# Layer norm tail: the last mean correction of the final two residual tiles moves from VectorE to GpSimd, through an SBUF copy made by ScalarE

A Trainium2 kernel in raw Bass, reviewed for correctness before it was run.

## The reference

~~~python
import jax
import jax.numpy as jnp
from jax import lax
import numpy as np
D_MODEL = 1024
BATCH = 1
SEQ = 512
DEPTH = 2
DEC_BATCH = 8
DEC_SEQ = 8
PAST_LEN = 512
PAGE_SIZE = 128
HEAD_DIM = 64
N_ATTN_HEADS = 8
D_ATTN = N_ATTN_HEADS * HEAD_DIM
D_CONV = D_MODEL - D_ATTN
D_MIX = D_ATTN + D_CONV
D_IN = 3 * D_ATTN + 2 * D_CONV
CONV_WIDTH = 31
CONV_HIST = CONV_WIDTH - 1
DIL_PAIRS = ((128, 1), (512, 4), (2048, 16))
WINDOW_MAX = max(w for w, _ in DIL_PAIRS)
QBLOCK = 128
ROT_DIM = HEAD_DIM // 4
ROPE_THETA = 500000.0
D_FF = -(-8 * D_MODEL // (3 * 256)) * 256
DN_ALPHA = (2 * DEPTH) ** 0.25
DN_BETA = (8 * DEPTH) ** -0.25
LN_EPS = 1e-5
NEG_INF = -1e30
kernel_name = 'hymba_dilated_conformer_decoder_step'
def _layernorm(x, g, b):
    xf = x.astype(jnp.float32)
    mu = jnp.mean(xf, axis=-1, keepdims=True)
    var = jnp.mean(jnp.square(xf - mu), axis=-1, keepdims=True)
    y = (xf - mu) * lax.rsqrt(var + LN_EPS)
    return (y * g.astype(jnp.float32) + b.astype(jnp.float32)).astype(x.dtype)
def _rmsnorm(x, g):
    xf = x.astype(jnp.float32)
    y = xf * lax.rsqrt(jnp.mean(jnp.square(xf), axis=-1, keepdims=True) + LN_EPS)
    return (y * g.astype(jnp.float32)).astype(x.dtype)
def _rope(x, pos):
    half = ROT_DIM // 2
    inv_freq = jnp.power(ROPE_THETA, -jnp.arange(half, dtype=jnp.float32) * 2.0 / ROT_DIM)
    ang = pos.astype(jnp.float32)[:, None] * inv_freq[None, :]
    cos = jnp.cos(ang)[None, :, None, :]
    sin = jnp.sin(ang)[None, :, None, :]
    xf = x.astype(jnp.float32)
    x1 = xf[..., :half]
    x2 = xf[..., half:ROT_DIM]
    out = jnp.concatenate([x1 * cos - x2 * sin, x2 * cos + x1 * sin, xf[..., ROT_DIM:]], axis=-1)
    return out.astype(x.dtype)
def _band_attention(q, k, v, w_sub):
    n, l, h, dh = q.shape
    nb = -(-l // QBLOCK)
    lp = nb * QBLOCK
    pad = lp - l
    qb = jnp.pad(q, ((0, 0), (0, pad), (0, 0), (0, 0))).reshape(n, nb, QBLOCK, h, dh)
    def key_blocks(t):
        tp = jnp.pad(t, ((0, 0), (QBLOCK, pad), (0, 0), (0, 0))).reshape(n, nb + 1, QBLOCK, h, dh)
        return jnp.concatenate([tp[:, :-1], tp[:, 1:]], axis=2)
    kb = key_blocks(k)
    vb = key_blocks(v)
    s = jnp.einsum('nbqhd,nbkhd->nbhqk', qb, kb, preferred_element_type=jnp.float32)
    blk = jnp.arange(nb)[:, None, None] * QBLOCK
    qpos = blk + jnp.arange(QBLOCK)[None, :, None]
    kpos = blk - QBLOCK + jnp.arange(2 * QBLOCK)[None, None, :]
    mask = (kpos >= 0) & (kpos <= qpos) & (kpos >= qpos - w_sub)
    s = jnp.where(mask[None, :, None], s, NEG_INF)
    lse = jax.nn.logsumexp(s, axis=-1)
    p = jnp.exp(s - lse[..., None])
    o = jnp.einsum('nbhqk,nbkhd->nbqhd', p.astype(vb.dtype), vb, preferred_element_type=jnp.float32)
    o = o.reshape(n, lp, h, dh)[:, :l]
    lse = lse.transpose(0, 1, 3, 2).reshape(n, lp, h)[:, :l]
    return o, lse
def _merge_dilations(outs, lses):
    wts = jax.nn.softmax(jnp.stack(lses, axis=0), axis=0)
    return jnp.sum(wts[..., None] * jnp.stack(outs, axis=0), axis=0)
def _by_residue(t, dil):
    b, s, h, dh = t.shape
    return t.reshape(b, s // dil, dil, h, dh).transpose(0, 2, 1, 3, 4).reshape(b * dil, s // dil, h, dh)
def _dilated_attention_prompt(q, k, v):
    b, s, h, dh = q.shape
    outs, lses = [], []
    for window, dil in DIL_PAIRS:
        l = s // dil
        o, lse = _band_attention(_by_residue(q, dil), _by_residue(k, dil), _by_residue(v, dil), window // dil)
        outs.append(o.reshape(b, dil, l, h, dh).transpose(0, 2, 1, 3, 4).reshape(b, s, h, dh))
        lses.append(lse.reshape(b, dil, l, h).transpose(0, 2, 1, 3).reshape(b, s, h))
    return _merge_dilations(outs, lses)
def _dilated_attention_sample(q, k_all, v_all):
    b, t, h, dh = q.shape
    buf = k_all.shape[1] - t
    outs, lses = [], []
    for window, dil in DIL_PAIRS:
        n_keys = window // dil + 1
        idx = buf + jnp.arange(t)[:, None] - dil * jnp.arange(n_keys)[None, :]
        valid = idx >= 0
        idx = jnp.maximum(idx, 0)
        kg = k_all[:, idx]
        vg = v_all[:, idx]
        s = jnp.einsum('bthd,btjhd->bthj', q, kg, preferred_element_type=jnp.float32)
        s = jnp.where(valid[None, :, None, :], s, NEG_INF)
        lse = jax.nn.logsumexp(s, axis=-1)
        p = jnp.exp(s - lse[..., None])
        outs.append(jnp.einsum('bthj,btjhd->bthd', p.astype(vg.dtype), vg, preferred_element_type=jnp.float32))
        lses.append(lse)
    return _merge_dilations(outs, lses)
def _dwconv_causal(u_hist, conv_w, conv_b):
    y = lax.conv_general_dilated(u_hist, conv_w[:, None, :], window_strides=(1,), padding='VALID',
                                 dimension_numbers=('NWC', 'WIO', 'NWC'), feature_group_count=D_CONV)
    return y + conv_b
def _mixer(h, pos, w_in, conv_w, conv_b, conv_ln_g, conv_ln_b, beta_attn, beta_conv, w_out, kv_past, conv_past):
    b, l, _ = h.shape
    z = h @ w_in
    q, k, v, g = jnp.split(z, [D_ATTN, 2 * D_ATTN, 3 * D_ATTN], axis=-1)
    q = _rope(q.reshape(b, l, N_ATTN_HEADS, HEAD_DIM), pos) * (HEAD_DIM ** -0.5)
    k = _rope(k.reshape(b, l, N_ATTN_HEADS, HEAD_DIM), pos)
    v = v.reshape(b, l, N_ATTN_HEADS, HEAD_DIM)
    if kv_past is None:
        o = _dilated_attention_prompt(q, k, v)
    else:
        k_all = jnp.concatenate([kv_past[0], k], axis=1)
        v_all = jnp.concatenate([kv_past[1], v], axis=1)
        o = _dilated_attention_sample(q, k_all, v_all)
    o = o.astype(h.dtype).reshape(b, l, D_ATTN)
    ga, gb = jnp.split(g, 2, axis=-1)
    u = ga * jax.nn.sigmoid(gb)
    if conv_past is None:
        u_hist = jnp.pad(u, ((0, 0), (CONV_HIST, 0), (0, 0)))
    else:
        u_hist = jnp.concatenate([conv_past, u], axis=1)
    cz = jax.nn.silu(_layernorm(_dwconv_causal(u_hist, conv_w, conv_b), conv_ln_g, conv_ln_b))
    merged = jnp.concatenate([_rmsnorm(o, beta_attn), _rmsnorm(cz, beta_conv)], axis=-1) @ w_out
    return merged, k, v, u_hist[:, -CONV_HIST:]
def _forward(x, c, pos, past_k, past_v, past_conv, params):
    (w_in, conv_w, conv_b, conv_ln_g, conv_ln_b, beta_attn, beta_conv, w_out,
     ln1_g, ln1_b, w_gate, w_up, w_down, ln2_g, ln2_b, w_ada, b_ada) = params
    new_k, new_v, new_conv = [], [], []
    for i in range(DEPTH):
        mod = jax.nn.silu(c) @ w_ada[i] + b_ada[i]
        sh1, sc1, g1, sh2, sc2, g2 = jnp.split(mod[:, None, :], 6, axis=-1)
        h = x * (1 + sc1) + sh1
        if past_k is None:
            kv_past, conv_past = None, None
        else:
            kv_past, conv_past = (past_k[i], past_v[i]), past_conv[i]
        mix, k, v, conv_state = _mixer(h, pos, w_in[i], conv_w[i], conv_b[i], conv_ln_g[i], conv_ln_b[i],
                                       beta_attn[i], beta_conv[i], w_out[i], kv_past, conv_past)
        x = _layernorm(DN_ALPHA * x + g1 * mix, ln1_g[i], ln1_b[i])
        h = x * (1 + sc2) + sh2
        f = (jax.nn.silu(h @ w_gate[i]) * (h @ w_up[i])) @ w_down[i]
        x = _layernorm(DN_ALPHA * x + g2 * f, ln2_g[i], ln2_b[i])
        if past_k is None:
            keep = min(WINDOW_MAX, x.shape[1])
            k = k[:, -keep:]
            v = v[:, -keep:]
        new_k.append(k)
        new_v.append(v)
        new_conv.append(conv_state)
    return x, jnp.stack(new_k), jnp.stack(new_v), jnp.stack(new_conv)
def setup_inputs(seed: int = 0) -> dict:
    key = jax.random.key(seed)
    ks = jax.random.split(key, 26)
    f32 = jnp.float32
    def nrm(k, shape, scale):
        return jax.random.normal(k, shape, f32) * scale
    buf = min(WINDOW_MAX, PAST_LEN)
    col_scale = jnp.ones((D_IN,), f32).at[2 * D_ATTN:3 * D_ATTN].set(DN_BETA)
    return {
        'x_prompt': nrm(ks[0], (BATCH, SEQ, D_MODEL), 1.0),
        'x_sample': nrm(ks[1], (DEC_BATCH, DEC_SEQ, D_MODEL), 1.0),
        'cache_k': nrm(ks[2], (DEPTH, DEC_BATCH, buf, N_ATTN_HEADS, HEAD_DIM), 1.0),
        'cache_v': nrm(ks[3], (DEPTH, DEC_BATCH, buf, N_ATTN_HEADS, HEAD_DIM), 1.0),
        'state_conv': nrm(ks[4], (DEPTH, DEC_BATCH, CONV_HIST, D_CONV), 0.5),
        'c_prompt': nrm(ks[5], (BATCH, D_MODEL), 1.0),
        'c_sample': nrm(ks[6], (DEC_BATCH, D_MODEL), 1.0),
        'w_in': nrm(ks[7], (DEPTH, D_MODEL, D_IN), D_MODEL ** -0.5) * col_scale,
        'conv_w': nrm(ks[8], (DEPTH, CONV_WIDTH, D_CONV), CONV_WIDTH ** -0.5),
        'conv_b': nrm(ks[9], (DEPTH, D_CONV), 0.02),
        'conv_ln_g': 1.0 + nrm(ks[10], (DEPTH, D_CONV), 0.05),
        'conv_ln_b': nrm(ks[11], (DEPTH, D_CONV), 0.02),
        'beta_attn': 1.0 + nrm(ks[12], (DEPTH, D_ATTN), 0.05),
        'beta_conv': 1.0 + nrm(ks[13], (DEPTH, D_CONV), 0.05),
        'w_out': nrm(ks[14], (DEPTH, D_MIX, D_MODEL), D_MIX ** -0.5 * DN_BETA),
        'ln1_g': 1.0 + nrm(ks[15], (DEPTH, D_MODEL), 0.05),
        'ln1_b': nrm(ks[16], (DEPTH, D_MODEL), 0.02),
        'w_gate': nrm(ks[17], (DEPTH, D_MODEL, D_FF), D_MODEL ** -0.5),
        'w_up': nrm(ks[18], (DEPTH, D_MODEL, D_FF), D_MODEL ** -0.5),
        'w_down': nrm(ks[19], (DEPTH, D_FF, D_MODEL), D_FF ** -0.5 * DN_BETA),
        'ln2_g': 1.0 + nrm(ks[20], (DEPTH, D_MODEL), 0.05),
        'ln2_b': nrm(ks[21], (DEPTH, D_MODEL), 0.02),
        'w_ada': nrm(ks[22], (DEPTH, D_MODEL, 6 * D_MODEL), 0.5 * D_MODEL ** -0.5),
        'b_ada': nrm(ks[23], (DEPTH, 6 * D_MODEL), 0.02),
    }
def reference(x_prompt, x_sample, cache_k, cache_v, state_conv, c_prompt, c_sample, w_in, conv_w, conv_b,
              conv_ln_g, conv_ln_b, beta_attn, beta_conv, w_out, ln1_g, ln1_b, w_gate, w_up, w_down,
              ln2_g, ln2_b, w_ada, b_ada):
    params = (w_in, conv_w, conv_b, conv_ln_g, conv_ln_b, beta_attn, beta_conv, w_out,
              ln1_g, ln1_b, w_gate, w_up, w_down, ln2_g, ln2_b, w_ada, b_ada)
    pos_prompt = jnp.arange(x_prompt.shape[1])
    pos_sample = PAST_LEN + jnp.arange(x_sample.shape[1])
    y_prompt, k_p, v_p, conv_p = _forward(x_prompt, c_prompt, pos_prompt, None, None, None, params)
    y_sample, k_s, v_s, conv_s = _forward(x_sample, c_sample, pos_sample, cache_k, cache_v, state_conv, params)
    return (y_prompt, y_sample, k_p, v_p, conv_p, k_s, v_s, conv_s)
_drawn_inputs = setup_inputs
def setup_inputs(seed=0):
    import zlib
    import numpy as np
    out = dict(_drawn_inputs(seed))
    spreads = {}
    factors = {'conv_b': 8.0, 'conv_ln_g': 8.0, 'conv_ln_b': 31.539, 'beta_attn': 8.0, 'beta_conv': 8.0}
    for name, (base, spread) in spreads.items():
        noise = np.random.default_rng([zlib.crc32(name.encode()), seed]).standard_normal(out[name].shape)
        drawn = base * np.exp(spread * noise) if base else spread * noise
        out[name] = jnp.asarray(drawn.astype(out[name].dtype))
    for name, factor in factors.items():
        out[name] = (out[name] * factor).astype(out[name].dtype)
    return out
~~~

## The kernel before

This version passed the check below.

Parts that the change does not touch are left out, as marked.

~~~python
from contextlib import ExitStack
import numpy as np
import concourse.bass as bass
from concourse import mybir
F32 = mybir.dt.float32
F32R = mybir.dt.float32r
ACT = mybir.ActivationFunctionType
ALU = mybir.AluOpType
P = 128
D = 1024
DEPTH = 2
SEQ = 512
NB, NT = 8, 8
NS = NB * NT
T = SEQ + NS
H = T // 2
HP_ = SEQ - H
KT = D // P
HD = 64
NH = 8
DA = NH * HD
CT = DA // P
FF = 2816
FT = FF // P
CW = 31
HIST = CW - 1
PAST = 512
NVEC = CT * CW + 5 * CT + 4 * KT
EPS = 1e-5
ALPHA = (2 * DEPTH) ** 0.25
SCALE = HD ** -0.5
NEG = -1e30
BEHIND = ((), (), (0,), (1,), (2, 3), (4, 5), (6,), (7,))
HF = KT
MOST = 3.0e38
M_ORDER = [*range(4, 8), *range(4)]
QB = SEQ // P
UNIT = KT * P
NR, NW = 2, 3
N_IN, N_OUT, N_GU = 2 * CT + 3 * CT, KT, 2 * FT
DN_K = (8, 8, 6)
N_DN = KT * len(DN_K)
OUT0 = N_IN
GU0 = OUT0 + N_OUT
DN0 = GU0 + N_GU
UL = DN0 + N_DN
QKV0 = 2 * CT
Z_IN = 0
Z_OUT = Z_IN + N_IN // 2
Z_GU = Z_OUT + N_OUT // 2
Z_DN = Z_GU + N_GU // 2
ZL = Z_DN + KT // 2
PLAIN = 2
FAST = FT - PLAIN
Q = 7
QW = KT // 2 * P
SLOTS = 2 * NW
GP = GU0 + 2 * PLAIN
PIECES = GP + Q * FAST + N_DN
POS_DN = 2 * (GP + (Q * FAST + 1) // 2)
POS_LAYER = POS_DN + 2 * N_DN
P1, P6, P7, P5, P2, P4, P3 = range(Q)
FAST_BANK = (0, 1, 2, 3, 0, 2, 3)
T2, T3, T1, T4 = range(4)
T_OF = {P6: T2, P7: T3, P5: T1, P4: T4}
def piece(l, u):
    l, u = l + u // UL, u % UL
    return l * PIECES + (u if u < GP else u - DN0 + GP + Q * FAST)
def quarter(l, i, j):
    return l * PIECES + GP + Q * (i - PLAIN) + j
START = [l * POS_LAYER + n for l in range(DEPTH)
         for n in [*range(0, 2 * GP, 2), *range(2 * GP, 2 * GP + Q * FAST), *range(POS_DN, POS_LAYER, 2)]]
def freed(n, size):
    return sum(s <= START[n] + size - 1 - SLOTS for s in START)
# ... lines 75 to 85 left out
NC_ = NB + 1
GW = 32
NG = P // GW
SECTIONS = 6 * DEPTH
QUAD = NG * 512
QUADS = 4 * SECTIONS
FIRST = 8
SH1, SC1, G1, SH2, SC2, G2 = range(6)
MOD_AT = [None, None, 0, 1, 2, 3, 4, 5, 0, 1, 2, 6]
ADA_BANK = (7, 7, 5, 7, 5, 7)
IN_QUADS = {8: 2, 9: 3, 10: 4, 11: 5, 12: 6, 13: 7, 14: 8, 15: 9}
OUT_QUADS = {16: (22, 3), 17: (22, 7), 18: (23, 3), 19: (23, 7), 20: (24, 3), 21: (24, 7), 22: (25, 3), 23: (25, 7)}
GU_QUAD0 = 24
DN_QUAD0 = GU_QUAD0 + FT
V_CW = 0
V_CB = V_CW + CT * CW
V_CG = V_CB + CT
V_CLB = V_CG + CT
V_BA = V_CLB + CT
V_BC = V_BA + CT
V_G1 = V_BC + CT
V_B1 = V_G1 + KT
V_G2 = V_B1 + KT
V_B2 = V_G2 + KT
E_OFF = [P * (q * (q + 1) // 2) for q in range(QB)]
E_ALL = P * QB * (QB + 1) // 2
PT_OFF = [0]
for _k in range(QB - 1):
    PT_OFF.append(PT_OFF[-1] + (QB - _k) * P)
SWAP = [i + 8 if i < 8 else i - 8 if i < 16 else i for i in range(32)]
KM = 5
CENTRED = ((0, 3), (3, 5), (5, 6), (6, 7), (7, 8))
NCEN = len(CENTRED)
TW, TG = 96, 6
PER = dict(h_f=2 * KT, hs_f=2 * KT, h_hi=2 * KT, h_lo=2 * KT, x_hat=2 * KT, ln_done=2 * KT,
           rope_done=2 * CT, vt_ps=2 * CT, vnat_ready=2 * CT, q_zero=1, qz_ready=2 * CT,
           s_ps=2 * QB * CT, s_free=2 * QB * CT, exp_ready=2 * QB * CT, rden_ready=CT, es_ready=2 * QB * CT,
           pt_ps=2 * QB * CT, pt_ready=2 * QB * CT, o_ps=CT, o_free=CT,
           ss_ps=CT, nms_ready=CT, exps_ready=CT, rdens_ready=CT, pts_ps=CT, pts_ready=2 * CT, os_ps=CT, os_ready=CT,
           ost_ps=CT, o_done=2 * CT, hist=16, hist_zero=1,
           conv_done=CT, c_sum=1, c_mean=1, c_cent=CT, c_sq=CT, c_rows=1, c_rows_sb=1, c_var=1, c_sd=1, c_rcol=1, c_spread=1,
           c_norm=CT, cz=CT, z_sq=CT, z_rows=1, z_rows_sb=1, p_sq=1, t_sq=1, o_rows=1, o_rows_sb=1, m_var=1, m_sd=1, m_rcol=1,
           m_spread=2, rstdc_sb=1, m_f=CT, m_hi=2 * CT, m_lo=2 * CT,
           ln_sum=4, ln_mean=2, ln_cent=2 * NCEN, ln_acc=2, ln_sq=2 * NCEN, ln_rows=2, ln_rows_sb=2, ln_rest=2,
           ln_cols=2, ln_var=2, ln_sd=2, ln_rcol=2, ln_rstd=4, a_f=FAST, a_hi=FT, a_lo=FT,
           t_f=4, t_hi=4, t_lo=4, w_sum=3 * FAST, first_out=FAST, read_out=4 * FAST, gate_two=FAST, vec_used=1)
class Steps:
    def __init__(self, eng, sem):
        self.eng, self.sem, self.n = eng, sem, 0
    def of(self, ins):
        ins.then_inc(self.sem, 1)
        self.n += 1
        return self.n
    def wait(self, n):
        if n:
            self.eng.wait_ge(self.sem, n)
    def link(self, ins):
        self.wait(self.of(ins))
    def restart(self):
        if self.n:
            self.wait(self.n)
            self.eng.sem_clear(self.sem)
            self.n = 0
def need(eng, sem, n):
    if n > 0:
        eng.wait_ge(sem, n)
def trunk(nc, xT, cT, ba_d, w_ada, w_mix, w_dn, kc_d, vc_d, st_d, vec_d, rope_d, eye_d, mp_d, msc_d, msn_d,
          y_d, k_d, v_d, cp_d, cs_d):
    with ExitStack() as ctx:
        def sb(name, shape, dt=F32, where=ctx):
            return where.enter_context(nc.sbuf_tensor("sb_" + name, shape, dt))
        s = {}
        for name in list(PER) + ["first_consts", "consts", "c_ready", "c_zero", "vec_in", "ada_used", "ada_sb",
                                 "ada_t", "ada_out", "mod_ready", "hi_ready", "lo_ready", "w_used", "dve_steps", "pool_steps",
                                 "k_st", "v_st", "cv_st", "y_st"]:
            s[name] = ctx.enter_context(nc.semaphore(name))
        w_in = [ctx.enter_context(nc.semaphore(f"w_in{j}")) for j in range(2 * NR)]
        z_free = [ctx.enter_context(nc.semaphore(f"z_free{j}")) for j in range(2)]
        x_in = [ctx.enter_context(nc.semaphore(f"x_in{j}")) for j in range(2)]
        big_in = [ctx.enter_context(nc.semaphore(f"big_in{j}")) for j in range(FIRST)]
        r_in = [ctx.enter_context(nc.semaphore(f"r_in{j}")) for j in range(2)]
        ca_in = [ctx.enter_context(nc.semaphore(f"ca_in{j}")) for j in range(2)]
        cb_in = [ctx.enter_context(nc.semaphore(f"cb_in{j}")) for j in range(2)]
# ... lines 169 to 209 left out
        with ExitStack() as a:
# ... lines 211 to 234 left out
            E = sb("E", [P, 2, E_ALL], where=a)
# ... lines 236 to 238 left out
            PT = sb("PT", [P, 2, E_ALL], where=a)
# ... lines 240 to 266 left out
        SQ, MEAN, ACC = (sq_x, sq_h), (mean_x, mean_h), (acc_x, acc_h)
        ps = ctx.enter_context(nc.psum_tensor("ps", [P, 8, 512], F32))
        A_AT = [(k + FT - 4 * (KT // 2)) % FT for k in range(FT)]
        raws = [w_raw[:, 0], w_raw[:, 1], w_two[:, 0], w_two[:, 1]]
        sel = eye[:].rearrange("p (g c) -> p g c", g=NG)[:, :, 0:NC_]
        Z = [ps[:, 0:2, 0:H], ps[:, 2:4, 0:H]]
        C_SUM, C_STAT, O_STAT = ps[:, 2:4, 0:H], ps[:, 6:8, 0:H], ps[:, 4:6, 0:H]
        C_COLS, M_COLS = ps[0:TW, 6, H + 32:H + 32 + TG], ps[0:TW, 4, H + 32:H + 32 + 2 * TG]
        MEAN_PS, REST_PS = ps[:, 6:8, 512 - H:512], ps[:, 6:8, 0:H]
        ROWS_PS = RSTD_PS = ps[:, 4:6, 0:H]
        COLS_PS = ps[0:TW, 5, H + 32:H + 32 + 2 * TG]
        var_col, sd_col, rstd_col = (cols[0:TW, j] for j in range(3))
        c_sd_col, c_rstd_col, ratio_col = (ccols[0:TW, j] for j in range(3))
        m_sd_col, m_rstd_col = (ccols[0:TW, j:j + 2].rearrange("p c j -> p (c j)") for j in (3, 5))
        def halves(t):
            return t.rearrange("p (h n) -> p h n", h=2)
        def by_seq(t):
# ... lines 284 to 315 left out
        def made(eng, l, i):
            if i < PLAIN:
                eng.wait_ge(z_free[1], z_taken(l, Z_GU, i))
            else:
                eng.wait_ge(s["a_f"], fast(l, i) + 1)
        def part_of(t):
            return {T1: hf[:, 0:KT // 2, 0:H], T3: hf[:, 0:KT // 2, H:T], T2: hf[:, KT // 2:KT, H:T], T4: hf[:, KT // 2:KT, 0:H]}[t]
# ... lines 323 to 326 left out
        QK_BANKS = [(4, 5)] * CT
        TS_BANKS = [(4, 7), (2, 3), (2, 3), (2, 3)]
        PV_BANK = [4, 0, 0, 0]
        OT_AT = [(4, 2 * P), (1, 0), (1, 0), (1, 0)]
        VT_BANKS = [(6, 5), (6, 5), (6, 5), (0, 1)]
# ... lines 332 to 431 left out
        def x_ready(eng, l, q, kt):
# ... lines 433 to 435 left out
            else:
                eng.wait_ge(s["x_hat"], (2 * l + q - 1) * KT + kt + 1)
        @block.gpsimd
        def _(pool):
            st = Steps(pool, s["pool_steps"])
            def modulate(l, q):
                for kt in range(KT):
                    hs, xs = by_seq(hf[:, kt % HF, SEQ:T]), by_seq(x[:, kt, SEQ:T])
                    x_ready(pool, l, q, kt)
                    st.link(nc.gpsimd.tensor_tensor(hs, xs, h_mul[:, kt, 1:].unsqueeze(2).to_broadcast([P, NB, NT]), ALU.mult))
                    nc.gpsimd.tensor_tensor(hs, hs, h_add[:, kt, 1:].unsqueeze(2).to_broadcast([P, NB, NT]), ALU.add)\
                        .then_inc(s["hs_f"], 1)
                st.restart()
            def spread_queries(l, p):
                pool.wait_ge(s["rope_done"], nth(l, "rope_done", 2 * p))
                pool.wait_ge(s["q_zero"], l + 1)
                for e in range(2):
                    own = Qz[e * HD:(e + 1) * HD, p, 0, e * NT:]
                    own = bass.AP(own.tensor, own.offset, [list(own.ap[0]), [2 * GW, NB // 2], [GW + 2 * NT, 2], [1, NT]])
                    nc.gpsimd.tensor_copy(own, qk[e * HD:(e + 1) * HD, p, SEQ:T].rearrange("p (g b t) -> p g b t", g=NB // 2, b=2))\
                        .then_inc(s["qz_ready"], 1)
            for l in range(DEPTH):
                modulate(l, 0)
                pool.wait_ge(s["w_used"], piece(l, 0) + 1)
                nc.gpsimd.memset(uP[:, :, 0:HIST], 0.0).then_inc(s["hist_zero"], 1)
                nc.gpsimd.memset(Qz[:], 0.0).then_inc(s["q_zero"], 1)
                for p in range(CT):
                    spread_queries(l, p)
                for q, z0 in enumerate((Z_OUT, Z_DN)):
                    for m in range(1, KM):
                        pool.wait_ge(z_free[m % 2], z_taken(l, z0, m // 2))
                        st.wait(st.n)
                        st.of(nc.gpsimd.tensor_tensor(ACC[q][:], (x[:, 0] if m == 1 else ACC[q][:]), x[:, m], ALU.add))
                    st.restart()
                    pool.sem_inc(s["ln_acc"], 1)
                    if q == 0:
                        modulate(l, 1)
        @block.scalar
        def _(act):
            def split(l, u):
                l, u = l + u // UL, u % UL
                if l >= DEPTH:
                    return
                n = piece(l, u)
                act.wait_ge(w_in[RAW_OF[l, u]], landed_at[l, u])
                need(act, s["w_used"], freed(n, 2))
                nc.scalar.activation(w_hi[:, slot(n):slot(n) + 2, :], w_raw[:, u % 2, :].rearrange("p (h n) -> p h n", h=2), ACT.Copy)\
                    .then_inc(s["hi_ready"], 1)
            def split_quarter(l, i, j):
                n = quarter(l, i, j)
                if j in (P1, P2, P4):
                    u = GU0 + 2 * i + (j == P4)
                    act.wait_ge(w_in[RAW_OF[l, u]], landed_at[l, u])
                else:
                    act.wait_ge(s["w_sum"], 3 * fast(l, i) + {P7: 1, P5: 1, P6: 2, P3: 3}[j])
                need(act, s["w_used"], freed(n, 1))
                nc.scalar.activation(w_hi[:, slot(n)], quarter_source(i, j), ACT.Copy).then_inc(s["hi_ready"], 1)
            def token_sum_high(l, t, ready):
                act.wait_ge(s["t_f"], nth(l, "t_f", ready))
                nc.scalar.activation(tt[:, t, :, 0], part_of(t), ACT.Copy).then_inc(s["t_hi"], 1)
            def multiplied(l, i, j):
                act.wait_ge(s["w_used"], quarter(l, i, j) + 1)
            def a_high(l, k):
                made(act, l, k)
                if k % 4 == 0 and k <= 16:
                    multiplied(l, FT - 1, (P6, P7, P5, P4, P3)[k // 4])
                nc.scalar.activation(a_hi[:, A_AT[k]], af[:, k], ACT.Copy).then_inc(s["a_hi"], 1)
            def computed(l, u):
                act.wait_ge(s["w_used"], piece(l, u) + 1)
            def modulate(l, q):
                def scaled(kt):
                    x_ready(act, l, q, kt)
                    nc.scalar.activation(hf[:, kt % HF, 0:SEQ], x[:, kt, 0:SEQ], ACT.Identity, scale=h_mul[:, kt, 0:1],
                                         bias=h_add[:, kt, 0:1]).then_inc(s["h_f"], 1)
                def high(k):
                    act.wait_ge(s["h_f"], nth(l, "h_f", q * KT + k))
                    act.wait_ge(s["hs_f"], nth(l, "hs_f", q * KT + k))
                    nc.scalar.activation(h_hi[:, k, :], hf[:, k % HF, :], ACT.Copy).then_inc(s["h_hi"], 1)
                for kt in range(2):
                    scaled(kt)
                    high(kt)
                scaled(2)
                for kt in range(3, KT):
                    scaled(kt)
                    high(kt - 1)
                high(KT - 1)
            def restore(kt, g, b):
                nc.scalar.activation(x[:, kt, :], x[:, kt, :], ACT.Identity, scale=g[:, kt:kt + 1], bias=b[:, kt:kt + 1])\
                    .then_inc(s["ln_done"], 1)
            def squares(l, q, c):
                act.wait_ge(s["ln_cent"], nth(l, "ln_cent", NCEN * q + c))
                if c >= 3:
                    k = CENTRED[c][0]
                    act.wait_ge(z_free[k % 2], z_taken(l, (Z_OUT, Z_DN)[q], k // 2))
                part = slice(*CENTRED[c])
                nc.scalar.activation(SQ[q][:, part], x[:, part], ACT.Square).then_inc(s["ln_sq"], 1)
            def norm_first(l, q):
                act.wait_ge(s["ln_sum"], nth(l, "ln_sum", 2 * q))
                nc.scalar.activation(halves(MEAN[q][:]), MEAN_PS, ACT.Copy, scale=1.0 / (KM * P)).then_inc(s["ln_mean"], 1)
            def norm_last(l, q):
                squares(l, q, NCEN - 1)
                act.wait_ge(s["ln_rows"], nth(l, "ln_rows", q))
                nc.scalar.activation(halves(rows[0:3 * GW, :]), ROWS_PS[0:3 * GW], ACT.Copy).then_inc(s["ln_rows_sb"], 1)
                act.wait_ge(s["ln_sum"], nth(l, "ln_sum", 2 * q + 1))
                nc.scalar.activation(halves(rows[3 * GW:P, :]), REST_PS[3 * GW:P], ACT.Square, scale=1.0 / D).then_inc(s["ln_rest"], 1)
                act.wait_ge(s["ln_var"], nth(l, "ln_var", q))
                nc.scalar.activation(sd_col, var_col, ACT.Sqrt, bias=eps[0:TW]).then_inc(s["ln_sd"], 1)
            def ada_copy(k):
                act.wait_ge(s["ada_used"], KT * (k + 1))
                need(act, s["ada_t"], k)
                nc.scalar.activation(turn_buffer(k), ps[:, ADA_BANK[k], :], ACT.Copy).then_inc(s["ada_sb"], 1)
            def exps(l, p):
                for i in range(2 * QB):
                    q, e = divmod(i, 2)
                    c = q * 2 + e
                    act.wait_ge(s["s_free"], nth(l, "s_free", p * 2 * QB + i))
                    blk = E[:, e, E_OFF[q]:E_OFF[q] + (q + 1) * P]
                    nc.scalar.activation(blk, blk, ACT.Exp, bias=nm8[p % 2][:, c:c + 1], scale=-1.0,
                                         accum_out=den8[p % 2][:, c:c + 1]).then_inc(s["exp_ready"], 1)
            def shares(l, p, e):
                act.wait_ge(s["rden_ready"], nth(l, "rden_ready", p))
                for q in range(QB):
                    c = q * 2 + e
                    blk = E[:, e, E_OFF[q]:E_OFF[q] + (q + 1) * P]
                    nc.scalar.activation(blk, blk, ACT.Copy, scale=rden8[p % 2][:, c:c + 1]).then_inc(s["es_ready"], 1)
            def turned(l, p, j0, j1):
                need(act, s["o_ps"], l * CT + p)
                for j in range(j0, j1):
                    e, k = divmod(j, QB)
                    n = (QB - k) * P
                    act.wait_ge(s["pt_ps"], nth(l, "pt_ps", p * 2 * QB + j))
                    nc.scalar.activation(PT[:, e, PT_OFF[k]:PT_OFF[k] + n], ps[:, 6 + j % 2, 0:n], ACT.Copy).then_inc(s["pt_ready"], 1)
            def values_by_token(l, p):
                for j, rows in enumerate((P, NS)):
                    act.wait_ge(s["vt_ps"], nth(l, "vt_ps", 2 * p + j))
                    bank, cols = VT_BANKS[p][j], slice(p * P, (p + 1) * P)
                    if j == 0:
                        nc.scalar.activation(vnat[:, 0:QB, cols], ps[:, bank, :].rearrange("p (k n) -> p k n", k=QB), ACT.Copy)\
                            .then_inc(s["vnat_ready"], 1)
                    else:
                        nc.scalar.activation(vnat[0:rows, QB, cols], ps[0:rows, bank, 0:P], ACT.Copy).then_inc(s["vnat_ready"], 1)
            def outputs(l, p):
                act.wait_ge(s["o_ps"], nth(l, "o_ps", p))
                nc.scalar.activation(oT[:, p, 0:SEQ], ps[:, 7, :], ACT.Copy).then_inc(s["o_free"], 1)
            def sample_exps(l, p):
                act.wait_ge(s["nms_ready"], nth(l, "nms_ready", p))
                nc.scalar.activation(Es[:, 0:T], Es[:, 0:T], ACT.Exp, bias=mxs[p][:, 1:2], scale=-1.0, accum_out=dens[p])\
                    .then_inc(s["exps_ready"], 1)
            def sample_turned(l, p):
# ... lines 585 to 587 left out
                nc.scalar.activation(PTs[:, 0:QB, :], ps[:, b0, :].rearrange("p (k n) -> p k n", k=QB), ACT.Copy)\
                    .then_inc(s["pts_ready"], 1)
                nc.scalar.activation(PTs[0:NS, QB, :], ps[0:NS, b1, 0:P], ACT.Copy).then_inc(s["pts_ready"], 1)
            def sample_outputs(l, p):
                act.wait_ge(s["os_ps"], nth(l, "os_ps", p))
# ... lines 593 to 595 left out
            def sample_own(l, p):
                act.wait_ge(s["ost_ps"], nth(l, "ost_ps", p))
                bank, o = OT_AT[p]
                for e in range(2):
                    own = ps[e * HD:(e + 1) * HD, bank, o + e * NT:]
                    own = bass.AP(own.tensor, own.offset, [list(own.ap[0]), [GW, NB // 2], [P + 2 * NT, 2], [1, NT]])
                    nc.scalar.activation(oT[e * HD:(e + 1) * HD, p, SEQ:T].rearrange("p (g b t) -> p g b t", g=NB // 2, b=2), own,
                                         ACT.Copy).then_inc(s["o_done"], 1)
            act.wait_ge(s["first_consts"], 16 * len(first_consts))
            act.wait_ge(s["c_zero"], 1)
            nc.scalar.activation(c_in[:, :, 0:NC_], c_raw[:], ACT.Silu).then_inc(s["c_ready"], 1)
            ada_copy(0)
            for l in range(DEPTH):
# ... lines 609 to 615 left out
                for w in range(1, N_IN):
                    computed(l, w - 1)
                    if w - 1 < QKV0:
                        if w % 2:
                            need(act, z_free[1], z_taken(l, Z_IN, (w - 1) // 2 - 1))
                            nc.scalar.activation(halves(sg[:]), Z[0], ACT.Sigmoid).then_inc(z_free[0], 1)
                    else:
                        p, j = divmod(w - 1 - QKV0, 3)
# ... lines 624 to 626 left out
                        else:
                            dst = vT[:, p]
                        nc.scalar.activation(halves(dst), Z[(w - 1) % 2], ACT.Copy).then_inc(z_free[(w - 1) % 2], 1)
                    split(l, w + 2)
                    if 2 <= w <= 5:
# ... lines 632 to 664 left out
                computed(l, N_IN - 1)
                nc.scalar.activation(halves(vT[:, CT - 1]), Z[1], ACT.Copy).then_inc(z_free[1], 1)
                exps(l, 3)
                values_by_token(l, 3)
# ... lines 669 to 679 left out
                act.wait_ge(s["c_sum"], l + 1)
                nc.scalar.activation(halves(meanc[:]), C_SUM, ACT.Copy, scale=1.0 / DA).then_inc(s["c_mean"], 1)
                outputs(l, 3)
                for c in range(CT):
# ... lines 684 to 687 left out
                act.wait_ge(s["c_rows"], l + 1)
                nc.scalar.activation(halves(rowsc[:]), C_STAT, ACT.Copy).then_inc(s["c_rows_sb"], 1)
                sample_exps(l, 3)
                nc.scalar.preload_act_table(ACT.Sqrt)
                sample_outputs(l, 2)
                act.wait_ge(s["c_var"], l + 1)
                nc.scalar.activation(c_sd_col, C_COLS, ACT.Sqrt, scale=1.0 / (GW * DA), bias=eps[0:TW]).then_inc(s["c_sd"], 1)
                nc.scalar.preload_act_table(ACT.Silu)
                sample_own(l, 2)
# ... lines 697 to 714 left out
                act.wait_ge(s["o_rows"], l + 1)
                nc.scalar.activation(halves(rowso[:]), O_STAT, ACT.Copy).then_inc(s["o_rows_sb"], 1)
                act.wait_ge(s["z_rows"], l + 1)
                nc.scalar.activation(halves(rowsc[:]), C_STAT, ACT.Copy).then_inc(s["z_rows_sb"], 1)
                act.wait_ge(s["m_var"], l + 1)
                nc.scalar.activation(m_sd_col, M_COLS, ACT.Sqrt, scale=1.0 / (GW * DA), bias=eps[0:TW]).then_inc(s["m_sd"], 1)
                for n in range(CT, 2 * CT):
                    act.wait_ge(s["m_f"], nth(l, "m_f", n - CT))
                    nc.scalar.activation(h_hi[:, M_ORDER[n], :], mt[:, n % 2, :], ACT.Copy).then_inc(s["m_hi"], 1)
                act.wait_ge(s["m_spread"], 2 * l + 2)
                nc.scalar.activation(halves(rstdc[:]), C_STAT, ACT.Copy).then_inc(s["rstdc_sb"], 1)
                for m in range(KT - 1):
                    u = OUT0 + m
# ... lines 728 to 743 left out
                for i in range(PLAIN - 1):
                    u = GU0 + 2 * i
                    computed(l, u)
                    need(act, z_free[1], z_taken(l, Z_GU, i - 1))
                    nc.scalar.activation(halves(gate[:]), Z[0], ACT.Silu).then_inc(z_free[0], 1)
                    split(l, u + 3)
                    if i == 0:
# ... lines 751 to 762 left out
                need(act, z_free[1], z_taken(l, Z_GU, PLAIN - 2))
                nc.scalar.activation(halves(gate[:]), Z[0], ACT.Silu).then_inc(z_free[0], 1)
                for j in (P7, P5, P2, P4):
                    split_quarter(l, PLAIN, j)
                restore(PLAIN - 1, pend[:, 0], pend[:, 1])
                for i in range(PLAIN, FT):
                    more = i < FT - 1
                    multiplied(l, i, P1)
                    need(act, s["gate_two"], fast(l, i))
                    nc.scalar.activation(mid[:], ps[:, 0, 0:H], ACT.Copy).then_inc(s["first_out"], 1)
                    split_quarter(l, i, P3)
                    if more:
# ... lines 775 to 823 left out
        def _(dve):
# ... lines 825 to 850 left out
            def add_second(l, i):
                r = raw_pair(i)
                dve.wait_ge(s["w_sum"], 3 * fast(l, i) + 1)
                nc.vector.tensor_tensor(r[:, 2], sums[:, 1], r[:, 0], ALU.add).then_inc(s["w_sum"], 1)
            def add_third(l, i):
                r = raw_pair(i)
                dve.wait_ge(s["w_sum"], 3 * fast(l, i) + 2)
                if i > PLAIN:
                    dve.wait_ge(s["lo_ready"], quarter(l, i - 1, P3) + 1)
                nc.vector.tensor_tensor(sums[:, 2], r[:, 2], r[:, 1], ALU.add).then_inc(s["w_sum"], 1)
            def multiplied(l, i, j):
                dve.wait_ge(s["w_used"], quarter(l, i, j) + 1)
# ... lines 863 to 872 left out
            def plain_output(l, i):
                computed(l, GU0 + 2 * i + 1)
                dve.wait_ge(z_free[0], z_taken(l, Z_GU, i))
                nc.vector.tensor_tensor(halves(af[:, i]), Z[1], halves(gate[:]), ALU.mult).then_inc(z_free[1], 1)
            def a_low(l, k):
                dve.wait_ge(s["a_hi"], nth(l, "a_hi", k))
                nc.vector.tensor_tensor(a_lo[:, k], af[:, k], a_hi[:, A_AT[k]].bitcast(F32), ALU.subtract).then_inc(s["a_lo"], 1)
            def computed(l, u):
                dve.wait_ge(s["w_used"], piece(l, u) + 1)
            def affine(g, b, sc, sh):
# ... lines 883 to 885 left out
                st.link(nc.vector.tensor_tensor(h_add[:], h_add[:], sh, ALU.add))
            def modulate(l, q, ahead, scale=None):
                for kt in range(-2, KT + 1):
                    if kt > 0:
# ... lines 890 to 936 left out
            def mix_residual(m, g):
# ... lines 938 to 945 left out
                if m > KM:
                    dve.wait_ge(s["ln_cent"], nth(l, "ln_cent", m - 3))
                nc.vector.tensor_tensor(x[:, m, :], x[:, m, :], dst, ALU.add).then_inc(z_free[u], 1)
            def ffn_residual(m, g):
                u, hs = m % 2, by_seq(gate[:, 0:NS])
                st.wait(st.n)
                if m > KM:
                    dve.wait_ge(s["ln_cent"], nth(l, "ln_cent", NCEN + m - 3))
                st.of(nc.vector.tensor_tensor(hs, sample_part(u), g[:, m, 1:].unsqueeze(2).to_broadcast([P, NB, NT]), ALU.mult))
                for z, part in prompt_halves(u, m):
                    st.of(nc.vector.scalar_tensor_tensor(out=x[:, m, part], in0=z, scalar=g[:, m, 0:1], in1=x[:, m, part],
                                                         op0=ALU.mult, op1=ALU.add))
                st.wait(st.n - 2)
                xs = by_seq(x[:, m, SEQ:T])
                nc.vector.tensor_tensor(xs, xs, hs, ALU.add).then_inc(z_free[u], 1)
            def centre(l, q, c):
                part = slice(*CENTRED[c])
                n = part.stop - part.start
                nc.vector.tensor_tensor(x[:, part], x[:, part], MEAN[q][:].unsqueeze(1).to_broadcast([P, n, T]), ALU.subtract)\
                    .then_inc(s["ln_cent"], 1)
            def norm_first(l, q):
                dve.wait_ge(s["ln_mean"], nth(l, "ln_mean", q))
                for j in range(2):
                    dve.wait_ge(z_free[j], z_taken(l, (Z_OUT, Z_DN)[q], (KM - j) // 2))
                for c in range(NCEN):
                    centre(l, q, c)
            def take_rest(l, q, k):
                xk = halves(x[:, k, :])
                st.of(nc.vector.scalar_tensor_tensor(out=xk, in0=REST_PS, scalar=-1.0 / D, in1=xk, op0=ALU.mult, op1=ALU.add))
            def norm_last(l, q):
                for j in range(2):
                    dve.wait_ge(z_free[j], z_taken(l, (Z_OUT, Z_DN)[q], KT // 2 - 1))
                dve.wait_ge(s["ln_rest"], nth(l, "ln_rest", q))
                for k in range(2):
                    take_rest(l, q, k)
                dve.wait_ge(s["ln_cols"], nth(l, "ln_cols", q))
                nc.vector.tensor_reduce(var_col, COLS_PS.rearrange("p (c j) -> p j c", c=2), mybir.AxisListType.X, ALU.add)\
                    .then_inc(s["ln_var"], 1)
                dve.wait_ge(s["ln_sd"], nth(l, "ln_sd", q))
                nc.vector.reciprocal(rstd_col, sd_col).then_inc(s["ln_rcol"], 1)
                for k in range(2, 4):
                    take_rest(l, q, k)
            def normalise(l, q, k):
                if k > 4:
                    if k == KT - 1:
                        dve.wait_ge(s["ln_sq"], nth(l, "ln_sq", NCEN * q + NCEN - 1))
                    take_rest(l, q, k)
                st.wait(st.n)
                xk = halves(x[:, k, :])
                if k == 0:
                    dve.wait_ge(s["ln_rstd"], nth(l, "ln_rstd", 2 * q))
                    st.of(nc.vector.tensor_tensor(xk[:, 0], xk[:, 0], RSTD_PS[:, 0], ALU.mult))
                    take_rest(l, q, 4)
                    dve.wait_ge(s["ln_rstd"], nth(l, "ln_rstd", 2 * q + 1))
                    ins = nc.vector.tensor_tensor(xk[:, 1], xk[:, 1], RSTD_PS[:, 1], ALU.mult)
                    st.wait(st.n)
                else:
                    ins = nc.vector.tensor_tensor(xk, xk, RSTD_PS, ALU.mult)
                ins.then_inc(s["x_hat"], 1)
            def ada_bias(sec):
                dst = (h_add[:], h_mul[:])[sec] if sec < 2 else section(0, sec)
                part = ps[:, ADA_BANK[sec // 2], sec % 2 * KT * NC_:(sec % 2 + 1) * KT * NC_].rearrange("p (k c) -> p k c", k=KT)
                bias = b_ada[:, sec, :].unsqueeze(2).to_broadcast([P, KT, NC_])
                dve.wait_ge(s["ada_t"], sec // 2 + 1)
                if sec % 6 in (SC1, SC2):
                    ins = nc.vector.scalar_tensor_tensor(out=dst, in0=part, scalar=1.0, in1=bias, op0=ALU.add, op1=ALU.add)
                else:
                    ins = nc.vector.tensor_tensor(dst, part, bias, ALU.add)
                ins.then_inc(s["ada_out"], 1)
            def rotate(l, p, j):
                u = QKV0 + 3 * p + j
                dve.wait_ge(z_free[u % 2], z_taken(l, Z_IN, u // 2))
                need(dve, s["rope_done"], l * 2 * CT + 2 * p + j)
                st.of(nc.vector.stream_shuffle(zswap[:], zraw[:, j, :], SWAP))
                st.of(nc.vector.tensor_tensor(zcos[:], zraw[:, j, :], rope[:, 0, :], ALU.mult))
                st.wait(st.n - 1)
                st.link(nc.vector.tensor_tensor(zswap[:], zswap[:], rope[:, 1, :], ALU.mult))
                nc.vector.tensor_tensor(qk[:, j * CT + p, :], zcos[:], zswap[:], ALU.add).then_inc(s["rope_done"], 1)
            def maxima(l, p, between=(0, 0, 0, 0)):
                for q in range(QB):
                    w = (q + 1) * P
                    for e in range(2):
# ... lines 1028 to 1031 left out
                        nc.vector.tensor_tensor_reduce(E[:, e, E_OFF[q]:E_OFF[q] + w], ps[:, 4 + i % 3, 0:w], mp[:, SEQ - w:SEQ],
                                                       -SCALE, MOST, ALU.add, ALU.min, nm8[p % 2][:, i:i + 1]).then_inc(s["s_free"], 1)
                    conv_taps(between[q], CT)
            def denominators(l, p):
# ... lines 1036 to 1064 left out
            for l in range(DEPTH):
# ... lines 1066 to 1131 left out
                for c in range(CT):
                    nc.vector.tensor_tensor(halves(y[:, c, :]), halves(y[:, c, :]), C_STAT, ALU.mult).then_inc(s["c_norm"], 1)
                for c in range(CT):
                    k = M_ORDER[c]
# ... lines 1136 to 1205 left out
                for i in range(PLAIN, FT):
# ... lines 1207 to 1220 left out
                    made(dve, l, i - 1)
                    nc.vector.tensor_tensor(up[:, H:T], ps[:, 2, 0:H], mid[:], ALU.add).then_inc(s["read_out"], 1)
                    if more:
                        split_quarter(l, i + 1, P6)
# ... lines 1225 to 1239 left out
                    multiplied(l, i, P4)
                    nc.vector.tensor_tensor(up[:, 0:H], ps[:, 2, 0:H], mid[:], ALU.add).then_inc(s["read_out"], 1)
                    if more:
                        split_quarter(l, i + 1, P2)
# ... lines 1244 to 1253 left out
                    dve.wait_ge(s["gate_two"], c + 1)
                    nc.vector.tensor_tensor(af[:, i], up[:], gate[:], ALU.mult).then_inc(s["a_f"], 1)
                    if l == 0 and i in (9, 17):
                        for sec in range(2):
# ... lines 1258 to 1288 left out
        def _(pe):
# ... lines 1290 to 1360 left out
            def rest_sum(l, q, k):
                if k == KM:
                    pe.wait_ge(s["ln_mean"], nth(l, "ln_mean", q))
                    if l == q == 0:
                        pe.wait_ge(s["ada_out"], G2 + 1)
                pe.wait_ge(s["ln_cent"], nth(l, "ln_cent", NCEN * q + k - 3))
                pe.wait_ge(z_free[k % 2], z_taken(l, (Z_OUT, Z_DN)[q], k // 2))
                ins = column_sums(x, REST_PS, (k,), k == KM, k == KT - 1)
                if k == KT - 1:
                    ins.then_inc(s["ln_sum"], 1)
            def square_rows(l, q, c0, c1):
                for c in range(c0, c1):
                    pe.wait_ge(s["ln_sq"], nth(l, "ln_sq", NCEN * q + c))
                tiles = range(CENTRED[c0][0], CENTRED[c1 - 1][1])
                for k0 in range(tiles.start - tiles.start % 3, tiles.stop, 3):
# ... lines 1376 to 1382 left out
            def norm_last(l, q):
                rest_sum(l, q, KT - 1)
                pe.wait_ge(s["ln_rows_sb"], nth(l, "ln_rows_sb", q))
                pe.wait_ge(s["ln_sq"], nth(l, "ln_sq", NCEN * (q + 1) - 1))
                for j in range(TG):
                    nc.tensor.matmul(COLS_PS[:, j:j + 1], SQ[q][:, KT - 1, j * TW:(j + 1) * TW], per_d, start=True, stop=True)
                pe.wait_ge(s["ln_rest"], nth(l, "ln_rest", q))
                for j in range(TG):
                    ins = nc.tensor.matmul(COLS_PS[:, TG + j:TG + j + 1], rows[:, j * TW:(j + 1) * TW], row_pick, start=True, stop=True)
                ins.then_inc(s["ln_cols"], 1)
                pe.wait_ge(s["ln_rcol"], nth(l, "ln_rcol", q))
                for i in range(2):
                    spread(RSTD_PS, rstd_col, range(i * TG // 2, (i + 1) * TG // 2)).then_inc(s["ln_rstd"], 1)
            def ada_quad(n):
                k, kt = divmod(n, KT)
# ... lines 1398 to 1585 left out
            for l in range(DEPTH):
# ... lines 1587 to 1730 left out
                for m in range(KT):
                    j = m % 2
                    for r in range(3):
# ... lines 1734 to 1736 left out
                        def hook(k):
                            if m == 0:
                                pe.wait_ge(s["a_lo"], nth(l, "a_lo", sum(DN_K[:r]) + k))
                            if l == 0 and k == 5:
                                if r == 1 and m == 1:
# ... lines 1742 to 1756 left out
TAPS = [[0, 0, 0, 5, 5, 5, 5, 5, 3, 5, 4, 0, 6, 7, 0, 8, 12, 0, 7, 7],
        [0, 0, 0, 5, 5, 5, 5, 3, 2, 2, 0, 0, 6, 7, 0, 8, 12, 0, 7, 7]]
TAPS_S = [2, 2, 2, 3]
TAPS_TAIL = [2, 6, 6]
def kernel(**v):
# ... lines 1762 to 1786 left out
    pos = np.concatenate([np.arange(SEQ), np.tile(PAST + np.arange(NT), NB)]).astype(f)
# ... lines 1788 to 1818 left out
    for name, a in ins.items():
        arrays[name] = np.ascontiguousarray(a)
        args[name] = nc.dram_tensor(name, a.shape, F32, kind="ExternalInput").ap()
    for name, shape in outs.items():
        args[name] = nc.dram_tensor(name, shape, F32, kind="ExternalOutput").ap()
# ... lines 1824 to 1836 left out
~~~

## The change

In both layer norms the residual tiles are centred with a mean taken over five tiles, and a remainder held in PSUM (`REST_PS`) is subtracted later by `take_rest`. The change relieves VectorE of that step for tiles 6 and 7. ScalarE scales `REST_PS` by `-1.0 / D` into `MEAN[q]`, which has served its first purpose by then. GpSimd, which cannot read PSUM, adds it to the two tiles while VectorE corrects and normalises the earlier ones. Two new semaphores, `ln_rest_sb` and `ln_less`, hand the data over.

~~~diff
--- before.py
+++ after.py
@@ -30,8 +30,9 @@
 ALPHA = (2 * DEPTH) ** 0.25
 SCALE = HD ** -0.5
 NEG = -1e30
 BEHIND = ((), (), (0,), (1,), (2, 3), (4, 5), (6,), (7,))
+BY_POOL = 6
 HF = KT
 MOST = 3.0e38
 M_ORDER = [*range(4, 8), *range(4)]
 QB = SEQ // P
@@ -126,9 +127,9 @@
            conv_done=CT, c_sum=1, c_mean=1, c_cent=CT, c_sq=CT, c_rows=1, c_rows_sb=1, c_var=1, c_sd=1, c_rcol=1, c_spread=1,
            c_norm=CT, cz=CT, z_sq=CT, z_rows=1, z_rows_sb=1, p_sq=1, t_sq=1, o_rows=1, o_rows_sb=1, m_var=1, m_sd=1, m_rcol=1,
            m_spread=2, rstdc_sb=1, m_f=CT, m_hi=2 * CT, m_lo=2 * CT,
            ln_sum=4, ln_mean=2, ln_cent=2 * NCEN, ln_acc=2, ln_sq=2 * NCEN, ln_rows=2, ln_rows_sb=2, ln_rest=2,
-           ln_cols=2, ln_var=2, ln_sd=2, ln_rcol=2, ln_rstd=4, a_f=FAST, a_hi=FT, a_lo=FT,
+           ln_cols=2, ln_var=2, ln_sd=2, ln_rcol=2, ln_rstd=4, ln_rest_sb=2, ln_less=2 * (KT - BY_POOL), a_f=FAST, a_hi=FT, a_lo=FT,
            t_f=4, t_hi=4, t_lo=4, w_sum=3 * FAST, first_out=FAST, read_out=4 * FAST, gate_two=FAST, vec_used=1)
 class Steps:
     def __init__(self, eng, sem):
         self.eng, self.sem, self.n = eng, sem, 0
@@ -467,8 +468,12 @@
                         st.wait(st.n)
                         st.of(nc.gpsimd.tensor_tensor(ACC[q][:], (x[:, 0] if m == 1 else ACC[q][:]), x[:, m], ALU.add))
                     st.restart()
                     pool.sem_inc(s["ln_acc"], 1)
+                    pool.wait_ge(s["ln_rest_sb"], nth(l, "ln_rest_sb", q))
+                    pool.wait_ge(s["ln_sq"], nth(l, "ln_sq", NCEN * q + NCEN - 1))
+                    for k in range(BY_POOL, KT):
+                        nc.gpsimd.tensor_tensor(x[:, k], x[:, k], MEAN[q][:], ALU.add).then_inc(s["ln_less"], 1)
                     if q == 0:
                         modulate(l, 1)
         @block.scalar
         def _(act):
@@ -537,8 +542,9 @@
                 act.wait_ge(s["ln_rows"], nth(l, "ln_rows", q))
                 nc.scalar.activation(halves(rows[0:3 * GW, :]), ROWS_PS[0:3 * GW], ACT.Copy).then_inc(s["ln_rows_sb"], 1)
                 act.wait_ge(s["ln_sum"], nth(l, "ln_sum", 2 * q + 1))
                 nc.scalar.activation(halves(rows[3 * GW:P, :]), REST_PS[3 * GW:P], ACT.Square, scale=1.0 / D).then_inc(s["ln_rest"], 1)
+                nc.scalar.activation(halves(MEAN[q][:]), REST_PS, ACT.Copy, scale=-1.0 / D).then_inc(s["ln_rest_sb"], 1)
                 act.wait_ge(s["ln_var"], nth(l, "ln_var", q))
                 nc.scalar.activation(sd_col, var_col, ACT.Sqrt, bias=eps[0:TW]).then_inc(s["ln_sd"], 1)
             def ada_copy(k):
                 act.wait_ge(s["ada_used"], KT * (k + 1))
@@ -985,12 +991,12 @@
                 nc.vector.reciprocal(rstd_col, sd_col).then_inc(s["ln_rcol"], 1)
                 for k in range(2, 4):
                     take_rest(l, q, k)
             def normalise(l, q, k):
-                if k > 4:
-                    if k == KT - 1:
-                        dve.wait_ge(s["ln_sq"], nth(l, "ln_sq", NCEN * q + NCEN - 1))
+                if k == 5:
                     take_rest(l, q, k)
+                if k >= BY_POOL:
+                    dve.wait_ge(s["ln_less"], nth(l, "ln_less", (KT - BY_POOL) * q + k - BY_POOL))
                 st.wait(st.n)
                 xk = halves(x[:, k, :])
                 if k == 0:
                     dve.wait_ge(s["ln_rstd"], nth(l, "ln_rstd", 2 * q))
~~~

## The check

The check is the build for the chip, then a run in the instruction-level simulator with its race detector on. The run must end, and the outputs must be finite and agree with the reference within bounds. The ways it can end:

A. it passes
B. a data race: two accesses to the same memory (SBUF, PSUM or DRAM) that nothing orders, a PSUM bank conflict among them
C. a semaphore race: a wait that different increments can meet, or an increment or clear that is not ordered with a wait and can change what the wait sees
D. deadlock or hang: instructions wait on each other for ever, whether the build finds the cycle, the simulator stops, or the run times out
E. NaN or inf turns up in an output or on the way
F. wrong values: finite, but they differ from the reference by more than the check allows
G. a read of memory that was never written or still holds another tile's data, or an access out of bounds
H. the build refuses the kernel: no space, an operand or instruction that the hardware rules do not allow, or a check of the builder such as low-precision accumulation
I. the chip stops the program with an error

## The review, before the run

**Order of events.** In ScalarE's `norm_last` the sequence is now:
- `squares(l, q, NCEN - 1)`
- the copy of `ROWS_PS`
- the `Square` of `REST_PS[3 * GW:P]`, which increments `ln_rest`
- the new `Copy` of all of `REST_PS` into `MEAN[q]`, which increments `ln_rest_sb`

GpSimd waits for `ln_rest_sb` and the last `ln_sq`, then adds to `x[:, 6]` and `x[:, 7]`. VectorE waits for `ln_less` before it multiplies those tiles.

**PSUM banks 6 and 7 (least trusted).** `REST_PS` is `ps[:, 6:8, 0:H]`, on all four quadrants.
- VectorE's `norm_last` waits for `ln_rest` and then runs `take_rest(l, q, 0)` and `take_rest(l, q, 1)`, both with `in0=REST_PS`.
- - Before the change, `ln_rest` came from ScalarE's only read of `REST_PS` in `norm_last`, so the two engines were ordered.
- Now the `Copy` is issued after the instruction that raises `ln_rest`, and VectorE never waits for `ln_rest_sb` before those reads.
- The `Copy` covers 576 elements per partition, and VectorE is released as it begins. Both engines read the same banks and quadrants with no edge between them.
- Nothing is overwritten, but the Trainium skill's page "PSUM — Partial Sum Buffer" counts a ScalarE read against a VectorE read of one bank and quadrant as a collision that returns wrong data.
- Nothing in the code shown orders the pair. The first `ln_less` wait comes in `normalise(6)`, long after. It recurs for both `q` and both layers.
- A wait for `ln_rest_sb` in VectorE's `norm_last`, or raising `ln_rest` only after the copy, would close it.

**`MEAN[q]` itself.**
- Overwriting the old mean is safe: `squares(..., NCEN - 1)` waits for the fifth `ln_cent`, so every `centre` has finished reading.
- The new contents live until both GpSimd adds are done, past the first `x_hat`.
- The allocations of `mean_x` and `mean_h` are not shown. If either shares bytes with `hf`, the next `modulate` could write there after `x_hat` 0 while GpSimd still reads. This is a second, smaller way to a race.

**`x[:, 6]` and `x[:, 7]`.**
- PE's column sums end with `ln_sum`, which precedes the `Copy` and so the adds.
- ScalarE's squares are covered by `ln_sq` at `NCEN * q + NCEN - 1`.
- VectorE's `centre` writes precede those squares through `ln_cent`.
- VectorE's multiply waits for the matching `ln_less`. Safe.

**Counts.** `ln_rest_sb=2` matches one increment per norm. `ln_less=2 * (KT - BY_POOL)` is 4 per layer. The wait index `2 * q + k - 6` gives 0, 1 and then 2, 3, matching the GpSimd order. Neither semaphore is cleared.

**Steps counters.** GpSimd calls `st.restart()` before the new code, and the new adds do not use `st`. On VectorE, tiles 6 and 7 skip `take_rest`, so `st.wait(st.n)` repeats an old count. Tile 4 is still corrected inside `normalise(0)` and tile 5 by `k == 5`, so no tile is missed or corrected twice.

**Deadlock.** GpSimd's new waits need only ScalarE's norm tail, which does not depend on the following GpSimd `modulate`. VectorE's wait for `ln_less` comes after it has produced everything ScalarE needs. No cycle appears.

**Later writes to banks 6 and 7.** That follows `ln_less` and therefore the `Copy`.

**Build and numerics.** GpSimd touches only SBUF. Shapes are `[P, T]` on every operand. The scaled copy plus add differs from the multiply and add of `take_rest` at most by rounding. About 130 semaphores are used.

The main uncertainty is whether the detector counts two unordered reads of one PSUM bank. The old placement of `ln_rest` suggests care on this point: `ln_sum` would have signalled the data earlier.

A 0.30, B 0.61, C 0.01, D 0.02, E 0.01, F 0.03, G 0.01, H 0.01, I 0.00

Forecast: B

## The result

The version failed with a data race.

~~~text
PsumBankConflict: PSUM bank conflict (core 0): DVE READ(ps) and the earlier Activation READ(ps) both use PSUM bank 6, partitions 0-31, and nothing orders them: the earlier instruction is Activation instruction #241 and engine DVE is only synchronized with Activation instructions through #240. Two engines may not access one 2048-byte PSUM bank within the same 32-partition quadrant at the same time, reads included and whether or not their bytes overlap (here partitions 0-127 on Activation and 0-127 on DVE): the bank is one single-ported RAM per partition and the hardware does not arbitrate. On trn2 the NEFF runs to completion and NRT reports TRAINIUM_NC_ERROR_TYPE_PSUM_COLLISION (NRT_EXEC_COMPLETED_WITH_ERR, code 1004), a colliding read can return corrupted data and a colliding Activation or DVE write is mostly dropped; measured for every pairing of a PE write, an Activation read or write and a DVE read or write in one block, clean across quadrants and across banks. Order the two with a semaphore wait, or put them on different banks. (neuron-cc's scheduler fences such pairs, in a pass concourse does not run; Tile serializes the accesses to each PSUM bank.)
Prior Instruction I-1402 : ACT Activation out=[dt.float32@sb_mean_x_set:[[576, 128], [1, 576]]] in=[dt.float32@ps_set+3072:[[4096, 128], [512, 2], [1, 288]], 0, -0.0009765625, 0] func=ActivationFunctionType.Copy  update:S[ln_rest_sb]++1
Current Instruction I-4246 : DVE TensorScalarPtr wait:S[ln_rest]>=1 out=[dt.float32@sb_x_set:[[4608, 128], [1, 576]]] in=[dt.float32@ps_set+3072:[[4096, 128], [512, 2], [1, 288]], -0.0009765625, dt.float32@sb_x_set:[[4608, 128], [1, 576]]] op0=AluOpType.mult reverse0=False op1=AluOpType.add reverse1=False apply_transpose=False is_tensor_scalar_addr=False is_scalar_tensor_tensor=True is_tensor_tensor_scan=False negate_second_output=False  update:S[dve_steps]++1
~~~

## The repair

A later version passed the same check. Against the failing version:

~~~diff
--- before.py
+++ after.py
@@ -975,39 +975,38 @@
                     dve.wait_ge(z_free[j], z_taken(l, (Z_OUT, Z_DN)[q], (KM - j) // 2))
                 for c in range(NCEN):
                     centre(l, q, c)
             def take_rest(l, q, k):
                 xk = halves(x[:, k, :])
                 st.of(nc.vector.scalar_tensor_tensor(out=xk, in0=REST_PS, scalar=-1.0 / D, in1=xk, op0=ALU.mult, op1=ALU.add))
             def norm_last(l, q):
                 for j in range(2):
                     dve.wait_ge(z_free[j], z_taken(l, (Z_OUT, Z_DN)[q], KT // 2 - 1))
-                dve.wait_ge(s["ln_rest"], nth(l, "ln_rest", q))
-                for k in range(2):
-                    take_rest(l, q, k)
+                dve.wait_ge(s["ln_rest_sb"], nth(l, "ln_rest_sb", q))
+                take_rest(l, q, 0)
                 dve.wait_ge(s["ln_cols"], nth(l, "ln_cols", q))
                 nc.vector.tensor_reduce(var_col, COLS_PS.rearrange("p (c j) -> p j c", c=2), mybir.AxisListType.X, ALU.add)\
                     .then_inc(s["ln_var"], 1)
                 dve.wait_ge(s["ln_sd"], nth(l, "ln_sd", q))
                 nc.vector.reciprocal(rstd_col, sd_col).then_inc(s["ln_rcol"], 1)
-                for k in range(2, 4):
+                for k in range(1, 3):
                     take_rest(l, q, k)
             def normalise(l, q, k):
-                if k == 5:
+                if k in (4, 5):
                     take_rest(l, q, k)
                 if k >= BY_POOL:
                     dve.wait_ge(s["ln_less"], nth(l, "ln_less", (KT - BY_POOL) * q + k - BY_POOL))
                 st.wait(st.n)
                 xk = halves(x[:, k, :])
                 if k == 0:
                     dve.wait_ge(s["ln_rstd"], nth(l, "ln_rstd", 2 * q))
                     st.of(nc.vector.tensor_tensor(xk[:, 0], xk[:, 0], RSTD_PS[:, 0], ALU.mult))
-                    take_rest(l, q, 4)
+                    take_rest(l, q, 3)
                     dve.wait_ge(s["ln_rstd"], nth(l, "ln_rstd", 2 * q + 1))
                     ins = nc.vector.tensor_tensor(xk[:, 1], xk[:, 1], RSTD_PS[:, 1], ALU.mult)
                     st.wait(st.n)
                 else:
                     ins = nc.vector.tensor_tensor(xk, xk, RSTD_PS, ALU.mult)
                 ins.then_inc(s["x_hat"], 1)
             def ada_bias(sec):
                 dst = (h_add[:], h_mul[:])[sec] if sec < 2 else section(0, sec)
                 part = ps[:, ADA_BANK[sec // 2], sec % 2 * KT * NC_:(sec % 2 + 1) * KT * NC_].rearrange("p (k c) -> p k c", k=KT)
~~~

## Which parts matter

Each of these was run through the same check:

- only the part of the repair at lines 984 to 986 (from `dve.wait_ge(s["ln_rest"], nth(l, "ln_rest", q))`) of the failing version: gave wrong values ("output 0 (1, 512, 1024): relative error 2.171e-02 (under 2e-2 is asked for); farthest at (0, 349, 152): 2.38207745552063 for 2.1636364459991455 / output 1 (8, 8, 1024): relative error 2.427e-02 (under 2e-2 is asked for); farthest at (0, 0, 175): -0.28622880578041077 for -0.47371137142181396 / output 2 (2, 1, 512, 8, 64): relative error 8.887e-03 (under 2e-2 is asked for); farthest at (1, 0, 5, 0, 26): -0.7994500398635864 for -0.6354401707649231")
- only the part of the repair at lines 992 to 995 (from `for k in range(2, 4):`) of the failing version: failed with a data race, as before
- only the part of the repair at lines 1004 to 1004 (from `take_rest(l, q, 4)`) of the failing version: failed with a data race, as before
- the repair without its part at lines 984 to 986 (from `dve.wait_ge(s["ln_rest"], nth(l, "ln_rest", q))`) of the failing version: failed with a data race, as before
- the repair without its part at lines 992 to 995 (from `for k in range(2, 4):`) of the failing version: gave wrong values ("output 0 (1, 512, 1024): relative error 3.885e-02 (under 2e-2 is asked for); farthest at (0, 349, 450): -0.4618060886859894 for -0.19319608807563782 / output 1 (8, 8, 1024): relative error 4.370e-02 (under 2e-2 is asked for); farthest at (2, 5, 476): -2.7312631607055664 for -3.0887398719787598 / output 2 (2, 1, 512, 8, 64): relative error 1.563e-02 (under 2e-2 is asked for); farthest at (1, 0, 349, 0, 26): -0.20406723022460938 for 0.05134633183479309")
- the repair without its part at lines 1004 to 1004 (from `take_rest(l, q, 4)`) of the failing version: gave wrong values ("output 0 (1, 512, 1024): relative error 3.556e-02 (under 2e-2 is asked for); farthest at (0, 50, 574): 0.07363741099834442 for -0.23525206744670868 / output 1 (8, 8, 1024): relative error 4.010e-02 (under 2e-2 is asked for); farthest at (2, 5, 476): -3.414987087249756 for -3.0887398719787598 / output 2 (2, 1, 512, 8, 64): relative error 1.278e-02 (under 2e-2 is asked for); farthest at (1, 0, 349, 4, 29): -0.7119654417037964 for -0.5030516982078552")

## Why

**The fault.** The change adds a second ScalarE read of `REST_PS` directly after the instruction that signals `ln_rest`:

- `nc.scalar.activation(halves(rows[3 * GW:P, :]), REST_PS[3 * GW:P], ACT.Square, ...)` raises `ln_rest`.
- `nc.scalar.activation(halves(MEAN[q][:]), REST_PS, ACT.Copy, scale=-1.0 / D)` raises `ln_rest_sb`.

VectorE's `norm_last` still waits only with `dve.wait_ge(s["ln_rest"], ...)` and then runs `take_rest(l, q, 0)` and `take_rest(l, q, 1)`, which read `REST_PS` too. Before the change, ScalarE's only read of `REST_PS` in `norm_last` was the one that raised `ln_rest`. Now VectorE is released just as ScalarE goes on to the `Copy`.

**The message.** The offset `ps_set+3072` is 6 × 512, the start of bank 6, and `[512, 2], [1, 288]` covers columns 0 to 287 of banks 6 and 7. The ScalarE instruction #241 carries `update:S[ln_rest_sb]++1`, so it is the new `Copy`. VectorE is ordered only through #240. The code order makes #240 the `Square` that raises `ln_rest`.

The VectorE instruction waits for `S[ln_rest]>=1` and writes `sb_x_set` at offset 0. It is the first `take_rest`, on tile 0, in the first norm. Both are reads, and they cover the same columns on all 128 partitions.

**What cures it.** The deciding line is `dve.wait_ge(s["ln_rest_sb"], nth(l, "ln_rest_sb", q))` in lines 984 to 986. The `Copy` raises that semaphore on completion, and ScalarE runs its instructions in order, so the `Square` is finished as well. The two engines' reads can then no longer overlap, which is a real cure.

The runs agree. Each run without lines 984 to 986 failed with the race as before. The run with only those lines got past the race and gave wrong values.

**What the other lines do.** Lines 984 to 986 also drop `take_rest(l, q, 1)`, so the remaining `take_rest` calls have to move along. The tiles that VectorE must correct once each are 0 to 5:

- Full repair: 0, then 1 and 2, then 3 inside `normalise(0)`, then 4 and 5. Each is corrected once.
- Only lines 984 to 986: 0, 2, 3, 4, 5. Tile 1 is never corrected.
- Without lines 992 to 995: 0, 2, 3, 3, 5. Tiles 1 and 4 are missed and tile 3 is corrected twice.
- Without line 1004: 0, 1, 2, 4, 4, 5. Tile 3 is missed and tile 4 is corrected twice.

This accounts for the three runs with wrong values. Lines 992 to 995 and 1004 have nothing to do with the race. In the full repair the corrections of tiles 1, 3 and 4 move to later places, and only that of tile 1 moves past the point where VectorE computes `var_col` and `rstd_col`.

A smaller repair would replace `ln_rest` by `ln_rest_sb` in that one wait and leave every `take_rest` where it was (not run).

**What stays open.** The effect of the moved corrections on time is not shown. Nor is it shown whether the failing version would have given right values had the reads not been checked.

## On a chip

It would probably do harm. The Trainium skill's page "PSUM — Partial Sum Buffer" states that a ScalarE read and a VectorE read overlapping in one bank and quadrant raise `PSUM_COLLISION` (status 1004) and mostly return wrong data, and here the wait releases VectorE just as the `Copy` follows. That the two reads do overlap in time in this kernel was not run on a chip.

## The review in hindsight

The review was right. The deciding step was "the `Copy` is issued after the instruction that raises `ln_rest`, and VectorE never waits for `ln_rest_sb` before those reads". It placed the increment against the new reader and then counted a read against a read as a conflict. The first remedy it named, a wait for `ln_rest_sb` in VectorE's `norm_last`, is the one that the runs confirm.

Two side remarks were weaker. It offered shared bytes under `MEAN[q]` as a second way to a race, yet the later version leaves that part alone and passes. It also stated "PE reaches its next modulated tiles only after `x_hat` of all tiles" as a finding, which is wrong: PE waits for `h_lo` tile by tile, in lines that are left out.

## What to carry to other kernels

When an instruction is added after one that already signals a semaphore, find every waiter on that semaphore: it says nothing about the new instruction. In PSUM, ask this of reads as well, because the check refuses a ScalarE read and a VectorE read of one bank and quadrant that nothing orders. When a repair moves steps of a per-tile list, write out which tiles each place handles. Three of the six runs with parts of the repair missed or doubled tiles and gave wrong values.
